# A change to a kernel

A Trainium2 kernel in raw Bass. Each change is traced through the code before it is run; then its result is given, and at the end why.

## The inputs

From the reference program:

~~~python
D_MODEL = 1024
BATCH = 1
SEQ = 256
DEPTH = 2
N_MIXERS = 2
MIX_WIDTH = D_MODEL
MEM_TOKENS = 256
MEM_HEADS = 4
MEM_WIDTH = MIX_WIDTH // 4
MEM_HEAD_DIM = MEM_WIDTH // MEM_HEADS
MAIN_WIDTH = MIX_WIDTH - MEM_WIDTH
ML_HEADS = 4
ML_HEAD_DIM = MAIN_WIDTH // ML_HEADS
ML_CHUNK = 64
CONV_WIDTH = 4
MLA_HEADS = 6
MLA_NOPE = 128
MLA_ROPE = 64
MLA_QK = MLA_NOPE + MLA_ROPE
MLA_V = MAIN_WIDTH // MLA_HEADS
Q_LORA = 384
KV_LORA = 128
ROPE_THETA = 10000.0
Q_BLOCK = 128
D_FF = 3584
N_EXPERTS = 8
TOP_K = 2
EPS = 1e-6
ML_IN = 4 * MAIN_WIDTH + 2 * ML_HEADS + MEM_WIDTH
MLA_IN = Q_LORA + KV_LORA + MLA_ROPE + MEM_WIDTH
kernel_name = "hybrid_mlstm_mla_memory_moe"
_drawn_inputs = setup_inputs
def setup_inputs(seed: int = 0) -> dict:
    key = jax.random.key(seed)
    ks = iter(jax.random.split(key, 48))
    f32 = jnp.float32
    nrm = lambda shape, fan_in: jax.random.normal(next(ks), shape, f32) * fan_in ** -0.5
    gain = lambda n: 1.0 + 0.02 * jax.random.normal(next(ks), (n,), f32)
    x = jax.random.normal(next(ks), (BATCH, SEQ, D_MODEL), f32)
    mem = jax.random.normal(next(ks), (BATCH, MEM_TOKENS, D_MODEL), f32)
    offset = jax.random.randint(next(ks), (BATCH, 1), 0, 1024, dtype=jnp.int32)
    positions = offset + jnp.arange(SEQ, dtype=jnp.int32)[None, :]
    return {
        "x": x, "mem": mem, "positions": positions,
        "mem_norm": gain(D_MODEL), "w_mem_kv": nrm((D_MODEL, 2 * MEM_WIDTH), D_MODEL),
        "ln_mix0": gain(D_MODEL), "w_in0": nrm((D_MODEL, ML_IN), D_MODEL),
        "conv_w0": nrm((CONV_WIDTH, 2 * MAIN_WIDTH), CONV_WIDTH),
        "b_i0": 0.1 * jax.random.normal(next(ks), (ML_HEADS,), f32),
        "b_f0": 3.0 + 0.1 * jax.random.normal(next(ks), (ML_HEADS,), f32),
        "h_norm0": gain(ML_HEAD_DIM), "mq_norm0": gain(MEM_HEAD_DIM), "mk_norm0": gain(MEM_HEAD_DIM),
        "w_out0": nrm((MIX_WIDTH, D_MODEL), MIX_WIDTH),
        "ln_ffn0": gain(D_MODEL), "w_gate0": nrm((D_MODEL, D_FF), D_MODEL),
        "w_up0": nrm((D_MODEL, D_FF), D_MODEL), "w_down0": nrm((D_FF, D_MODEL), D_FF),
        "ln_mix1": gain(D_MODEL), "w_in1": nrm((D_MODEL, MLA_IN), D_MODEL),
        "cq_norm1": gain(Q_LORA), "ckv_norm1": gain(KV_LORA),
        "w_uq1": nrm((Q_LORA, MLA_HEADS * MLA_QK), Q_LORA),
        "w_ukv1": nrm((KV_LORA, MLA_HEADS * (MLA_NOPE + MLA_V)), KV_LORA),
        "q_norm1": gain(MLA_QK), "k_norm1": gain(MLA_QK),
        "mq_norm1": gain(MEM_HEAD_DIM), "mk_norm1": gain(MEM_HEAD_DIM),
        "w_out1": nrm((MIX_WIDTH, D_MODEL), MIX_WIDTH),
        "ln_ffn1": gain(D_MODEL), "w_router1": nrm((D_MODEL, N_EXPERTS), D_MODEL),
        "we_gate1": nrm((N_EXPERTS, D_MODEL, D_FF), D_MODEL),
        "we_up1": nrm((N_EXPERTS, D_MODEL, D_FF), D_MODEL),
        "we_down1": nrm((N_EXPERTS, D_FF, D_MODEL), D_FF),
    }
def setup_inputs(seed=0):
    import zlib
    import numpy as np
    out = dict(_drawn_inputs(seed))
    spreads = {}
    factors = {'mem_norm': 3.296,
     'b_i0': 64.0,
     'mq_norm0': 8.0,
     'mk_norm0': 4.388,
     'ln_mix1': 3.004,
     'cq_norm1': 4.691,
     'ckv_norm1': 3.122,
     'q_norm1': 2.763,
     'k_norm1': 4.873,
     'mq_norm1': 8.0,
     'mk_norm1': 8.0,
     'ln_ffn1': 4.959}
    for name, (base, spread) in spreads.items():
        noise = np.random.default_rng([zlib.crc32(name.encode()), seed]).standard_normal(out[name].shape)
        drawn = base * np.exp(spread * noise) if base else spread * noise
        out[name] = __import__('jax').numpy.asarray(drawn.astype(out[name].dtype))
    for name, factor in factors.items():
        out[name] = (out[name] * factor).astype(out[name].dtype)
    return out
~~~

## The kernel

This version passes the check below. Parts that the changes do not touch are left out, as marked.

~~~python
from contextlib import ExitStack
import concourse.bass as bass
from concourse import mybir
F32 = mybir.dt.float32
F32R = mybir.dt.float32r
I32 = mybir.dt.int32
ALU = mybir.AluOpType
ACT = mybir.ActivationFunctionType
AX = mybir.AxisListType.X
P = 128
EPS = 1e-6
ROPE_THETA = 10000.0
# ... lines 13 to 32 left out
):
    _, S, D = x.shape
    TB = S // P
    KD = D // P
# ... lines 37 to 44 left out
    TAPS = conv_w0.shape[0]
# ... lines 46 to 60 left out
    with ExitStack() as ctx:
        sem_of = {}
        def sem(name):
            if name not in sem_of:
                sem_of[name] = ctx.enter_context(nc.semaphore(name))
            return sem_of[name]
        def sb(name, shape, dt=F32, scope=ctx):
            return scope.enter_context(nc.sbuf_tensor(name, shape, dt))
        B = [ctx.enter_context(nc.psum_tensor(f"bank{i}", [P, 512], F32)) for i in range(8)]
# ... lines 70 to 73 left out
        xT_hi = sb("xT_hi", [P, KD, S], F32R)
        xT_lo = sb("xT_lo", [P, KD, S], F32R)
        xr = sb("xr", [P, TB, D])
        ident = sb("ident", [P, P])
        ones = sb("ones", [P, P])
        upto = sb("upto", [P, 2, P])
        before = sb("before", [P, P])
        negmask = sb("negmask", [P, 3, P])
        iota = sb("iota", [P, P])
        earlier = sb("earlier", [P, NE, NE])
        gain_rows = sb("gain_rows", [P, P])
        gains = sb("gains", [P, P])
        conv_rows = sb("conv_rows", [TAPS * QKB, P])
# ... lines 87 to 89 left out
        w_router = sb("w_router", [P, KD, NE])
# ... lines 91 to 110 left out
        convw = sb("convw", [P, TAPS * QKB])
# ... lines 112 to 114 left out
        with part:
# ... lines 116 to 125 left out
            qk_in = sb("qk_in", [P, 2, QB, S + TAPS - 1], scope=part)
# ... lines 127 to 171 left out
        wr_wide = hnorm_bc[:, 0:2 * KD * NE]
# ... lines 173 to 185 left out
        def k_halves(w, c0, n):
            v = w.rearrange("(j k p) n -> j p k n", j=2, p=P)
            return [add_chunk((KD // 2, n), v[j, :, :, c0:c0 + n]) for j in range(2)]
        C_MEM = k_halves(w_mem_kv, 0, 2 * MEMW)[0]
        C_GM = k_halves(w_in0, 4 * MAIN, 2 * LH + MEMW)[0]
        C_QK = len(chunks)
        for t in range(8):
            k_halves(w_in0, t * 384, 384)
        C_V = C_QK + 8
        C_OUT0 = len(chunks)
# ... lines 196 to 216 left out
        UP, DOWN = (KD // 2, FC), (2, D)
# ... lines 218 to 223 left out
        def raw_piece(c, shape, half):
            k0, nk = pieces_of(shape)[half]
            return view(raw, c % RAW_SLOTS, shape)[:, k0:k0 + nk, :]
# ... lines 227 to 231 left out
        xT = (xT_hi, xT_lo)
# ... lines 233 to 238 left out
        N_EARLY = 2 * KD
# ... lines 240 to 244 left out
        three_banks = lambda t, tb: B[(6, 4, 0, 6, 4, 6)[t - TILE_UKV] + tb]
        q2 = [scr[:, 0:4, :].rearrange("p a b -> p (a b)")[:, i * H12 * ROPE:(i + 1) * H12 * ROPE].rearrange(
            "p (t h a d) -> p t h a d", t=TB, h=AH, a=2) for i in range(2)]
        last_pair = scr[:, 4:6, :].rearrange("p a b -> p (a b)")
        q_squares = [None, (last_pair[:, 0:384], last_pair[:, 384:768]),
                     (c1[:, 1, 0:384], flat3(c2[:, :, :])[:, 0:384])]
        k_squares = kT[:, :, :].rearrange("p h s -> p (h s)")
# ... lines 252 to 257 stand in the diff
            return sizes.get(c, UP)
        block = ctx.enter_context(nc.Block())
        @block.sync
        def _(sp):
            for t in range(TB):
                sp.dma_start(mem_rows[t], mem.rearrange("o (b p) d -> p (o b) d", p=P)[:, t, :]).then_inc(
                    sem(f"mem_here{t}"), 16)
            shape0, src0 = sizes[C_MEM], straight[C_MEM]
            for half, there in enumerate((sem("first_half_here"), raw_here[0])):
                k0, nk = pieces_of(shape0)[half]
                sp.dma_start(raw_piece(C_MEM, shape0, half), src0[:, k0:k0 + nk, :]).then_inc(there, 16)
# ... lines 269 to 301 left out
                def step(c, f, last=None, more=more):
                    for w in (gate, up):
                        for j in range(2):
                            fetch(c, UP, w(j, f), more)
                            c += 1
                    if last is not None:
                        for j in range(2):
                            fetch(c, DOWN, down(j, last), more)
                            c += 1
# ... lines 311 to 366 left out
        def _(pool):
            n = 0
            def step(ins):
                nonlocal n
                n += 1
                ins.then_inc(sem("pool_step"), 1)
# ... lines 373 to 379 left out
            fill(ident[:, :], 0.0, [[-1, P]], 0, 1, ALU.not_equal, 1.0)
# ... lines 381 to 396 left out
            step(pool.memset(qk_in[:, :, :, 0:TAPS - 1], 0.0))
# ... lines 398 to 448 left out
        def _(pe):
            def mm(o, a, b, start, stop, **kw):
                return pe.matmul(o, a, b, start=start, stop=stop, skip_group_check=True, **kw)
            def transpose_rows(src, nk, bank0=0, normed=None, after=None):
                for t in range(TB):
                    if after is not None:
                        pe.wait_ge(sem(after[0]), after[1] + t + 1)
                    if normed is not None:
                        pe.wait_ge(sem("rows_normed"), normed + t + 1)
                    for k in range(0, nk, 2):
                        for kk in (k, k + 1):
                            last = pe.transpose(B[bank0 + k // 2][:, (kk - k) * S + t * P:(kk - k) * S + (t + 1) * P],
                                                src(t, kk), ident[:, :])
                        if t == TB - 1:
                            last.then_inc(sem("xT_psum"), 1)
            def keep_busy(n, bank):
                for _ in range(n):
                    pe.transpose(B[bank][:, 0:P], ident[:, :], ident[:, :])
            tiles = [0]
            def columns(parts, n, bank, ready=None, between=None, rows_first=False, turn_order=(1, 2, 3, 4), inside=None,
# ... lines 469 to 475 left out
                for j, (c, shape, ks) in enumerate(parts):
                    if j == 1 and between:
                        between()
                    if rows_first and j == len(parts) - 1:
                        pe.wait_ge(lo_ready, 2 * c + 2)
                        for tb in range(TB):
                            for half, (k0, nk) in enumerate(pieces_of(shape)):
                                w = [split_piece(x, c, shape, half) for x in wS]
                                for i, k in enumerate(ks[k0:k0 + nk]):
# ... lines 485 to 489 left out
                                elif half == 1:
                                    last.then_inc(sem("first_rows"), 1)
                        continue
                    for half, (k0, nk) in enumerate(pieces_of(shape)):
                        if ready is not None:
                            pe.wait_ge(sem("xT_ready"), ready + turn_order[ks[k0] // 2])
                        pe.wait_ge(lo_ready, 2 * c + half + 1)
                        w = [split_piece(x, c, shape, half) for x in wS]
                        for i, k in enumerate(ks[k0:k0 + nk]):
# ... lines 499 to 531 left out
            def full(c, n):
                return [(c, (KD // 2, n), range(0, 4)), (c + 1, (KD // 2, n), range(4, 8))]
            pe.wait_ge(sem("ident_ready"), 1)
            keep_busy(12, 6)
            for t in range(TB):
                pe.wait_ge(sem(f"mem_here{t}"), 16)
                for k in range(KD):
                    last = pe.transpose(B[k // 2][:, (k % 2) * S + t * P:(k % 2) * S + (t + 1) * P],
                                        mem_rows[t][:, k * P:(k + 1) * P], ident[:, :])
                    if t == TB - 1 and k % 2:
                        last.then_inc(sem("xT_psum"), 1)
                if t == 0:
                    pe.wait_ge(sem("early_rows_here"), 16 * len(EARLY))
                    pe.transpose(B[4][:, 0:N_EARLY], gain_rows[0:N_EARLY, :], ident[0:N_EARLY, 0:N_EARLY]).then_inc(
                        sem("gains_psum"), 1)
            keep_busy(28, 5)
            def x_turned():
                pe.wait_ge(sem("gains_ready"), 1)
                transpose_rows(lambda t, k: xr[:, t, k * P:(k + 1) * P], KD, bank0=4, normed=0)
# ... lines 551 to 554 left out
            def rest_turned():
                pe.wait_ge(sem("rows_here"), 16 * N_ROW_DMAS)
                pe.transpose(B[2][:, 0:P], gain_rows[:, :], ident[:, :])
                pe.transpose(B[3][:, 0:TAPS * QKB], conv_rows[:, :], ident[0:TAPS * QKB, 0:TAPS * QKB]).then_inc(
                    sem("gains_psum"), 1)
            def gates_turned():
                pe.wait_ge(sem("tile_evacuated"), 1)
                for g in range(2):
                    for t in range(TB):
                        last = pe.transpose(B[6][0:LH, g * S + t * P:g * S + (t + 1) * P],
                                            gm[:, t, g * LH:(g + 1) * LH], ident[:, :])
                last.then_inc(sem("gates_psum"), 1)
                for pair in range(2):
                    for t in range(TB):
                        last = pe.transpose(B[7][:, pair * S + t * P:pair * S + (t + 1) * P],
                                            gm[:, t, 2 * LH + pair * P:2 * LH + (pair + 1) * P], ident[:, :])
                last.then_inc(sem("qmT_psum"), 1)
            def keys_turned():
                pe.wait_ge(sem("km_normed"), 1)
                for pair in range(2):
                    for t in range(TB):
                        last = pe.transpose(B[4][:, pair * S + t * P:pair * S + (t + 1) * P],
                                            km[:, t, pair * P:(pair + 1) * P], ident[:, :])
                last.then_inc(sem("kmT_psum"), 1)
            def peaks():
                pe.wait_ge(sem("gate_rows_ready"), 1)
                for g, row in enumerate((3, 5)):
                    for t in range(TB):
                        last = pe.transpose(B[5][:, (g * TB + t) * LH:(g * TB + t + 1) * LH],
                                            gr[:, row, t * P:(t + 1) * P], ident[0:LH, 0:LH])
# ... lines 585 to 589 left out
            for t in range(4):
# ... lines 591 to 594 left out
                for j in range(2):
                    c = C_QK + 2 * t + j
                    for half in range(2):
                        pe.wait_ge(lo_ready, 2 * c + half + 1)
                        w = [split_piece(x, c, (4, 384), half) for x in wS]
                        for q in range(QB):
                            dst = B[2 * (t % 2) + q // 2][:, (q % 2) * S:(q % 2 + 1) * S]
                            for i in range(2):
                                k = 4 * j + 2 * half + i
                                for a, b in TERMS:
                                    last = mm(dst, w[a][:, i, q * P:(q + 1) * P], xT[b][:, k, :],
                                              start=(k == 0 and q % 2 == 0 and (a, b) == (0, 0)),
                                              stop=(k == KD - 1 and (a, b) == TERMS[-1]))
# ... lines 608 to 625 left out
            def mem_turned(layer):
                for hd in range(MH):
                    pe.wait_ge(sem("mem_probs"), MH * layer + hd + 1)
                    for t in range(TB):
                        for mb in range(2):
                            last = pe.transpose(B[hd][:, (t * 2 + mb) * P:(t * 2 + mb + 1) * P],
                                                pm(t, hd)[:, mb * P:(mb + 1) * P], ident[:, :])
# ... lines 633 to 663 left out
                    mm(bank[:, S:S + LD + 1], decay[:, hd, P:S], vA[:, 0, hd, 0:LD + 1], True, False)
                    mm(bank[:, S:S + LD + 1], decay[:, hd, S:S + P], vA[:, 1, hd, 0:LD + 1], False, True).then_inc(
                        sem("mnum_psum"), 1)
            pe.wait_ge(sem("decay_exp"), LH)
            proj(full(C_V, 384), 384, between=lambda: mem_scores(0, kmTs_0))
            pe.wait_ge(sem("kmT_ready"), 1)
            proj(full(C_V + 2, 384), 384, between=lambda: mem_turned(0))
# ... lines 671 to 681 stand in the diff
            proj(full(C_OUT0 + 2, 512), 512, ready=8, rows_first=True, inside=lambda: block_turned(0))
            def ffn_piece(c, j, which, tb):
                w = [split_piece(x, c + j // 2, UP, j % 2) for x in wS]
                for i in range(2):
                    k = 2 * j + i
                    for a, b in TERMS:
                        last = mm(B[2 * which + tb][:, :], xT[a][:, k, tb * P:(tb + 1) * P], w[b][:, i, :],
                                  start=(k == 0 and (a, b) == (0, 0)), stop=(k == KD - 1 and (a, b) == TERMS[-1]))
# ... lines 690 to 698 left out
            def act_turned(n):
                pe.wait_ge(sem("act_done"), n + 1)
                for q in range(FB):
                    for tb in range(TB):
                        last = pe.transpose(B[2 + q // 2][:, (q % 2) * S + tb * P:(q % 2) * S + (tb + 1) * P],
                                            act_f[:, tb * FC + q * P:tb * FC + (q + 1) * P], ident[:, :])
# ... lines 705 to 712 left out
                    for t in range(TB):
                        for half in range(2):
                            for a, b in TERMS:
                                last = mm(B[4 + 2 * t + half][:, :], aT[a][:, j, t * P:(t + 1) * P],
                                          w[b][:, 0, half * 512:(half + 1) * 512],
                                          start=(start and j == 0 and (a, b) == (0, 0)), stop=False)
                    last.then_inc(piece_used, 1)
# ... lines 720 to 726 stand in the diff
                        last.then_inc(piece_used, 1)
                    elif j == 1:
                        block_turned(1)
            ffn_in(C_FFN + 2, 1, 0)
            def ffn_step(i, n, start, middle=None):
                c, more = C_FFN + 4, 6 * i
                pe.wait_ge(sem("silu_done"), n + 1)
# ... lines 734 to 737 left out
            def last_turned():
                pe.wait_ge(sem("silu_done"), NF)
                pe.wait_ge(sem("act_done"), NF)
                for tb in range(TB):
                    for q in range(FB):
                        last = pe.transpose(B[tb][:, q * P:(q + 1) * P], act_f[:, tb * FC + q * P:tb * FC + (q + 1) * P],
                                            ident[:, :])
# ... lines 745 to 763 left out
            transpose_rows(lambda t, k: h[:, t, k * P:(k + 1) * P], KD, after=("rows_added", TB))
# ... lines 765 to 774 left out
            for pair in range(2):
                for t in range(TB):
                    last = pe.transpose(B[2][:, pair * S + t * P:pair * S + (t + 1) * P],
                                        c2[:, t, ROPE + pair * P:ROPE + (pair + 1) * P], ident[:, :])
# ... lines 779 to 782 left out
            def heads_turned(src, b, dst):
                for hd in (2 * b, 2 * b + 1):
                    for t in range(TB):
                        last = pe.transpose(dst[:, (hd % 2) * S + t * P:(hd % 2) * S + (t + 1) * P],
                                            src[:, t, hd, 0:NOPE], ident[:, :])
                last.then_inc(sem("headsT_psum"), 1)
            def pair_turned(src, j, dst):
                for t in range(TB):
                    last = pe.transpose(dst[:, t * P:(t + 1) * P],
                                        src[:, t, 2 * j:2 * j + 2, :].rearrange("p h d -> p (h d)"), ident[:, :])
# ... lines 793 to 818 left out
            def probs_turned(hd):
                pe.wait_ge(sem("probs_ready"), hd + 1)
                for i in range(3):
                    last = pe.transpose(B[4 + hd % 4][:, i * P:(i + 1) * P], scr[:, hd, i * P:(i + 1) * P], ident[:, :])
                last.then_inc(sem("pT_psum"), 1)
            def values(hd):
# ... lines 825 to 829 left out
                if hd % 2:
                    last.then_inc(sem("xT_psum"), 1)
            def mem_rows_turned():
                for kk in range(2):
                    for t in range(TB):
                        last = pe.transpose(B[3][:, kk * S + t * P:kk * S + (t + 1) * P],
                                            y[:, t, MAIN + kk * P:MAIN + (kk + 1) * P], ident[:, :])
                last.then_inc(sem("xT_psum"), 1)
# ... lines 838 to 871 left out
            for t in range(TB):
                pe.wait_ge(sem("rows_added"), 2 * TB + t + 1)
                for k in range(KD):
                    last = pe.transpose(B[2 * t + k // 4][:, (k % 4) * P:(k % 4 + 1) * P], h[:, t, k * P:(k + 1) * P], ident[:, :])
                    if k % 4 == 3:
                        last.then_inc(sem("router_psum"), 1)
            for t in range(TB):
                pe.wait_ge(sem("router_first"), t + 1)
                pe.wait_ge(sem("router_second"), t + 1)
                for k in range(KD):
                    last = mm(B[4 + t][:, 0:KD * NE], hT[t][:, k * P:(k + 1) * P], wr_wide[:, k * NE:(k + KD) * NE], k == 0, k == KD - 1)
# ... lines 883 to 891 left out
            def gather(u, rows):
                pe.wait_ge(sem("onehot_ready"), u + 1)
                for k in range(KD):
# ... lines 895 to 909 left out
            def turn_rows():
                for t in range(TB):
                    last = pe.transpose(B[3][:, t * P:(t + 1) * P], F(onehot[:, t, :]), ident[:, :])
                last.then_inc(sem("rows_turned"), 1)
            def gathered_turned(u):
                pe.wait_ge(sem("rows_gathered"), 16 * u)
                for k in range(KD):
                    last = pe.transpose(B[k // 4][:, (k % 4) * P:(k % 4 + 1) * P], xg[:, k * P:(k + 1) * P], ident[:, :])
                    if k % 4 == 3:
                        last.then_inc(sem("gather_psum"), 1)
            def e_in(c, which, more, gathered=None):
                for j in range(4):
# ... lines 922 to 925 left out
                    for i in range(2):
                        k = 2 * j + i
                        for a, b in TERMS:
                            last = mm(B[which][:, :], xT[a][:, k, 0:P], w[b][:, i, :],
                                      start=(k == 0 and (a, b) == (0, 0)), stop=(k == KD - 1 and (a, b) == TERMS[-1]))
                    last.then_inc(piece_used, 1)
            def e_turn(n):
                pe.wait_ge(sem("eact_done"), n + 1)
                for q in range(FB):
                    last = pe.transpose(B[2][:, q * P:(q + 1) * P], act_f[:, q * P:(q + 1) * P], ident[:, :])
                last.then_inc(sem("eaT_psum"), 1)
            def e_turn_halves(n):
                pe.wait_ge(sem("eact_done"), n + 1)
                for q in range(FB):
                    last = pe.transpose(B[(2, 6)[q // 2]][:, (q % 2) * P:(q % 2 + 1) * P], act_f[:, q * P:(q + 1) * P],
                                        ident[:, :])
# ... lines 942 to 1037 left out
        def _(act):
            steps = [0]
            def step(ins):
                steps[0] += 1
                ins.then_inc(sem("act_step"), 1)
            def settle():
                act.wait_ge(sem("act_step"), steps[0])
            done = [0]
            def split_high(p, shape, more=0, lap=0):
# ... lines 1047 to 1049 left out
                elif half == 0 or p == 2 * C_MEM + 1:
# ... lines 1051 to 1053 left out
                act.activation(split_piece(w_hi, c, shape, half), raw_piece(c, shape, half), ACT.Copy).then_inc(hi_ready, 1)
            def splits_to(p):
                while done[0] <= p:
                    split_high(done[0], shape_of(done[0] // 2))
                    done[0] += 1
# ... lines 1059 to 1072 left out
            def high_T(nk, base, gain, bank0=0, after=None, k0=0):
                for b in range(nk // 2):
                    act.wait_ge(sem("xT_psum"), base + b + 1)
                    if after is not None:
                        act.wait_ge(piece_used, after + b + 1)
                    for kk in range(2):
                        k = 2 * b + kk
                        ins = act.activation(xT_hi[:, k0 + k, :], B[bank0 + b][:, kk * S:(kk + 1) * S], ACT.Copy,
                                             scale=1.0 if gain is None else gains[:, gain + k:gain + k + 1])
                    ins.then_inc(sem("xT_hi_ready"), 1)
# ... lines 1083 to 1085 left out
            for name in EARLY:
                a, vec = rows[name]
                act.dma_start(gain_rows[a:a + KD, :], vec.rearrange("(k p) -> k p", p=P)).then_inc(
# ... lines 1089 to 1096 left out
            act.activation(gains[:, 0:N_EARLY], B[4][:, 0:N_EARLY], ACT.Copy).then_inc(sem("gains_ready"), 1)
# ... lines 1098 to 1100 left out
            high_T(4, 2, G["mem"] + 4, bank0=2, k0=4)
# ... lines 1102 to 1107 left out
            high_T(KD, 4, G["mix0"], bank0=4, after=0)
# ... lines 1109 to 1111 left out
            for t in range(TB):
                act.activation(vm[:, t, :], B[t][:, MEMW:2 * MEMW], ACT.Copy, scale=stat[:, 4, t:t + 1]).then_inc(
# ... lines 1114 to 1116 left out
            for tb in range(TB):
                ins = act.activation(gm[:, tb, :], tile_bank(0, tb)[:, 0:264], ACT.Copy)
            ins.then_inc(sem("tile_evacuated"), 1)
            def qk_out(t):
# ... lines 1121 to 1123 left out
                for b in range(2):
                    n = min(2, QB - 2 * b)
                    act.activation(qk_in[:, t % 2, 2 * b:2 * b + n, TAPS - 1:],
                                   B[2 * (t % 2) + b][:, 0:n * S].rearrange("p (q s) -> p q s", q=n), ACT.Copy)
                for q in range(QB):
                    b = QB * t + q
                    w = (TAPS - 1) * QKB + b
                    ins = act.activation(qkT[:, b, :], B[2 * (t % 2) + q // 2][:, (q % 2) * S:(q % 2 + 1) * S], ACT.Copy,
# ... lines 1132 to 1135 left out
            act.activation(gains[:, N_EARLY:P], B[2][:, N_EARLY:P], ACT.Copy).then_inc(sem("gains_ready"), 1)
            act.activation(convw[:, :], B[3][:, 0:TAPS * QKB], ACT.Copy).then_inc(sem("gains_ready"), 1)
# ... lines 1138 to 1140 left out
            settle()
# ... lines 1142 to 1149 left out
            act.activation(kmT[:, :, :].rearrange("p a s -> p (a s)"), B[4][:, :], ACT.Copy).then_inc(sem("kmT_ready"), 1)
# ... lines 1151 to 1156 left out
            splits_to(2 * C_V + 3)
            qk_out(3)
            splits_to(2 * C_V + 7)
# ... lines 1160 to 1168 left out
            def mem_turned(layer, pmT):
                for hd in range(MH):
                    act.wait_ge(sem("mem_pT_psum"), MH * layer + hd + 1)
                    act.activation(pmT(hd), by_block(B[hd][:, :]), ACT.Copy).then_inc(sem("mem_pT"), 1)
            def values_out(t):
                whole(C_V + 2 * t + 2)
                for tb in range(TB):
                    ins = act.activation(vA[:, tb, 2 * t:2 * t + 2, 0:LD],
                                         tile_bank(1 + t, tb)[:, 0:384].rearrange("p (h d) -> p h d", h=2), ACT.Copy)
                ins.then_inc(sem("tile_evacuated"), 1)
            def gates_out(t):
                if t == 0:
                    whole(C_V + 6)
                for tb in range(TB):
                    if t == 1 and tb == 0:
                        act.wait_ge(sem("first_rows"), 1)
                    if t == 1 and tb == 1:
                        whole(C_V + 8)
# ... lines 1187 to 1190 left out
            splits_to(2 * C_V + 9)
            mem_turned(0, pmT_0)
            splits_to(2 * C_V + 11)
# ... lines 1194 to 1197 left out
            splits_to(2 * C_V + 15)
            act.wait_ge(sem("mem_out_psum"), 1)
            splits_to(2 * C_OUT0)
# ... lines 1201 to 1208 left out
            splits_to(2 * C_OUT0 + 3)
            gates_out(1)
            high_T(KD, 8, None)
            splits_to(2 * C_OUT0 + 7)
# ... lines 1213 to 1219 left out
            act.wait_ge(sem("tile_evacuated"), copied(TILE_OUT0))
            for t in range(TB):
                half_sumsq(t, 0)
            for t in range(TB):
                act.wait_ge(sem("rows_added"), t + 1)
                half_sumsq(t, 1)
                for b in range(2):
# ... lines 1227 to 1234 stand in the diff
                act.wait_ge(piece_used, 2 * (c + more))
                if not isinstance(n, int) or n > 0:
                    act.wait_ge(sem("act_done"), n)
                for tb in range(TB):
                    ins = act.activation(silu_g[:, tb * FC:(tb + 1) * FC], B[tb][:, :], ACT.Silu,
                                         scale=stat[:, 4, 36 + tb:37 + tb])
                ins.then_inc(sem("silu_done"), 1)
            def high_act(n):
                for b in range(2):
                    act.wait_ge(sem("aT_psum"), 2 * n + b + 1)
                    ins = act.activation(aT_hi[:, 2 * b:2 * b + 2, :].rearrange("p q s -> p (q s)"), B[2 + b][:, :], ACT.Copy)
# ... lines 1246 to 1267 left out
            for tb in range(TB):
                act.wait_ge(sem("aT_psum"), 2 * (NF - 1) + tb + 1)
                act.activation(xT_hi[:, 0:FB, tb * P:(tb + 1) * P], B[tb][:, :].rearrange("p (q s) -> p q s", q=FB),
                               ACT.Copy).then_inc(sem("aT_hi_last"), 1)
# ... lines 1272 to 1274 left out
            high_T(KD, 16, G["mix1"])
# ... lines 1276 to 1278 left out
            for tb in range(TB):
                ins = act.activation(c1[:, tb, :], tile_bank(TILE_IN1, tb)[:, :], ACT.Copy,
# ... lines 1281 to 1292 left out
            for tb in range(TB):
                ins = act.activation(c2[:, tb, :], tile_bank(TILE_IN1 + 1, tb)[:, 0:320], ACT.Copy,
# ... lines 1295 to 1299 left out
            def ukv_out(i):
                whole(C_UKV + i + 1)
                for part_i, dst in ((0, kS), (1, vS)):
                    for tb in range(TB):
                        src = three_banks(TILE_UKV + i, tb)[:, :].rearrange("p (h d) -> p h d", h=2)
                        ins = act.activation(dst[:, tb, 2 * i:2 * i + 2, :], src[:, :, part_i * NOPE:(part_i + 1) * NOPE],
                                             ACT.Copy, scale=stat[:, 4, L0 + 2 + tb:L0 + 3 + tb])
                    ins.then_inc(sem("keys_copied" if part_i == 0 else "tile_evacuated"), 1)
            def uq_out(i):
                whole(C_UQ + i + 1)
                for tb in range(TB):
                    ins = act.activation(qS[:, tb, 2 * i:2 * i + 2, :].rearrange("p h d -> p (h d)"),
                                         three_banks(TILE_UQ + i, tb)[:, 0:384], ACT.Copy,
# ... lines 1313 to 1325 left out
            def turned(dst, src, n, **kw):
                act.wait_ge(sem("headsT_psum"), n)
                act.activation(dst, src, ACT.Copy, **kw).then_inc(sem("headsT_ready"), 1)
# ... lines 1329 to 1336 left out
            act.activation(qmT[:, :, :].rearrange("p a s -> p (a s)"), B[2][:, :], ACT.Copy).then_inc(sem("qmT_copied"), 1)
# ... lines 1338 to 1358 left out
            def probs_turned(hd):
                act.wait_ge(sem("pT_psum"), hd + 1)
                act.activation(pT[:, hd, :], B[4 + hd % 4][:, 0:384], ACT.Copy).then_inc(sem("pT_ready"), 1)
# ... lines 1362 to 1381 left out
            high_T(2, 22, None, bank0=3, k0=6)
# ... lines 1383 to 1385 left out
            high_T(2, 23, None, bank0=2)
            probs_exp(5)
            probs_turned(4)
            high_T(2, 24, None, bank0=3, k0=2)
# ... lines 1390 to 1392 left out
            high_T(2, 25, None, bank0=0, k0=4)
# ... lines 1394 to 1397 left out
            for t in range(TB):
                act.wait_ge(sem("router_psum"), 2 * t + 1)
                act.activation((act_f, silu_g)[t][:, 0:512], B[2 * t][:, :], ACT.Copy).then_inc(sem("router_first"), 1)
# ... lines 1401 to 1404 left out
            for t in range(TB):
                act.activation(xr[:, t, :], h[:, t, :], ACT.Copy).then_inc(sem("rows_kept"), 1)
            def gathered(u):
                for b in range(2):
                    act.wait_ge(sem("gather_psum"), 2 * u + b + 1)
                    for kk in range(4):
                        k = 4 * b + kk
                        ins = act.activation(xT_hi[:, k, 0:P], B[b][:, kk * P:(kk + 1) * P], ACT.Copy,
# ... lines 1413 to 1419 left out
            def e_high(n):
                act.wait_ge(sem("eaT_psum"), n + 1)
                act.activation(aT_hi[:, :, 0:P], B[2][:, :].rearrange("p (q s) -> p q s", q=FB), ACT.Copy).then_inc(
                    sem("eaT_hi"), 1)
            def keep_gate(u):
                act.wait_ge(sem("slots_known"), u + 1)
                act.activation(gslot[:, :], slot[:, 0:2], ACT.Copy).then_inc(sem("turned"), 1)
            def unit(u, last=False):
# ... lines 1428 to 1447 left out
                for b in range(2):
                    act.wait_ge(sem("eaT_half_psum"), 2 * u + b + 1)
                    act.activation(aT_hi[:, 2 * b:2 * b + 2, 0:P], B[(2, 6)[b]][:, 0:2 * P].rearrange("p (q s) -> p q s", q=2),
                                   ACT.Copy).then_inc(sem("eaT_half_hi"), 1)
# ... lines 1452 to 1457 left out
                if last:
                    act.wait_ge(sem("rows_turned"), u - (NE - 1) + 1)
                    act.activation(onehotT[:, :], B[3][:, 0:S], ACT.Copy).then_inc(sem("onehotT_ready"), 1)
# ... lines 1461 to 1465 left out
                for half in range(2):
                    if last and half:
                        act.wait_ge(piece_used, 2 * (C_MOE + FFN_CHUNKS + more))
                    act.activation((ys_hi if last else y_out)[:, half * 512:(half + 1) * 512], B[4 + half][:, :], ACT.Copy,
# ... lines 1470 to 1492 left out
        def _(dve):
            steps = [0]
            def step(ins):
                steps[0] += 1
                ins.then_inc(sem("dve_step"), 1)
            def settle():
                dve.wait_ge(sem("dve_step"), steps[0])
            def chain(ins):
                step(ins)
                settle()
# ... lines 1503 to 1508 left out
            def splits_to(p):
                while done[0] <= p:
                    split_low(done[0], shape_of(done[0] // 2))
                    done[0] += 1
# ... lines 1513 to 1535 left out
            def low_T(nk, base, gain, bank0=0, k0=0):
                for b in range(nk // 2):
                    dve.wait_ge(sem("xT_hi_ready"), base + b + 1)
                    for kk in range(2):
                        k = 2 * b + kk
                        ins = dve.scalar_tensor_tensor(
                            out=xT_lo[:, k0 + k, :], in0=B[bank0 + b][:, kk * S:(kk + 1) * S],
                            scalar=1.0 if gain is None else gains[:, gain + k:gain + k + 1],
                            in1=F(xT_hi[:, k0 + k, :]), op0=ALU.mult, op1=ALU.subtract)
                    ins.then_inc(sem("xT_ready"), 1)
            dve.wait_ge(sem("gains_ready"), 1)
            low_T(4, 0, G["mem"])
            splits_to(2 * C_MEM + 1)
            low_T(4, 2, G["mem"] + 4, bank0=2, k0=4)
# ... lines 1550 to 1557 left out
            low_T(KD, 4, G["mix0"], bank0=4)
# ... lines 1559 to 1589 left out
                              ALU.mult).then_inc(sem("km_normed"), 1)
            splits_to(2 * C_QK + 7)
            dve.wait_ge(sem("gate_ln"), 1)
            settle()
            chain(dve.tensor_tensor(gr[:, 2, :], gr[:, 2, :], gr[:, 1, :], ALU.subtract))
            dve.wait_ge(sem("consts_ready"), 1)
            chain(dve.memset(gr[:, 7, :], 1.0))
            chain(dve.tensor_tensor_scan(gr[:, 6, :], gr[:, 7, :], gr[:, 2, :], 0.0, ALU.mult, ALU.add))
# ... lines 1598 to 1604 stand in the diff
                        settle()
                    for q in range(QB):
                        b = QB * t + q
                        ins = dve.scalar_tensor_tensor(
                            out=qkT[:, b, :], in0=qk_in[:, t % 2, q, tap:tap + S],
                            scalar=convw[:, tap * QKB + b:tap * QKB + b + 1], in1=qkT[:, b, :],
                            op0=ALU.mult, op1=ALU.add)
                        if tap == 0 and q == QB - 1:
# ... lines 1613 to 1618 stand in the diff
            splits_to(2 * C_QK + 11)
            dve.wait_ge(sem("gate_cols_psum"), 1)
            chain(dve.tensor_copy(small[:, 0:2 * TB * LH], B[5][:, 0:2 * TB * LH]))
            conv(1)
            splits_to(2 * C_QK + 13)
            dve.wait_ge(sem("peak_psum"), 1)
            for hd in range(LH):
                peak = B[6 + hd // 2][:, (hd % 2) * S:(hd % 2 + 1) * S]
                step(dve.tensor_scalar(decay[:, hd, 0:S], peak, small[:, hd:hd + 1], 0.0, ALU.subtract, ALU.max))
# ... lines 1628 to 1634 stand in the diff
            dve.tensor_scalar(kmTs_0, kmT[:, :, :], small[:, 40:41], float(MD) ** -0.5, ALU.mult, ALU.mult).then_inc(
                sem("mem_ops_ready"), 1)
            for hd in range(LH):
# ... lines 1638 to 1644 stand in the diff
                    step(dve.tensor_reduce(msmall[:, 3, hd:hd + MH + 1:MH],
                                           B[hd][:, :].rearrange("p (t s) -> p t s", t=TB), AX, ALU.max))
                settle()
                dve.scalar_tensor_tensor(out=msmall[:, 1, :], in0=msmall[:, 3, :], scalar=-1.0, in1=msmall[:, 0, :],
                                         op0=ALU.mult, op1=ALU.mult).then_inc(sem("mem_bias"), 1)
            def mem_out(layer):
                dve.wait_ge(sem("mem_probs"), MH * (layer + 1))
                chain(dve.reciprocal(msmall[:, 3, :], msmall[:, 2, :]))
                dve.wait_ge(sem("mem_out_psum"), layer + 1)
                dve.tensor_tensor(
                    y[:, :, MAIN:].rearrange("p t (h d) -> p t h d", h=MH),
# ... lines 1656 to 1662 stand in the diff
            splits_to(2 * C_V + 13)
            for hd in range(LH):
                dve.wait_ge(sem("mscores_psum"), hd + 1)
                if hd == 0:
                    settle()
# ... lines 1668 to 1674 stand in the diff
                dve.wait_ge(sem("head_sumsq"), hd + 1)
                den = B[hd][:, LD:LD + S + 1:S]
                step(dve.tensor_scalar(small[:, 24 + hd:24 + hd + LH + 1:LH], den, -1.0, None, ALU.mult))
                settle()
                step(dve.tensor_tensor(rec[:, :, hd], small[:, 24 + hd:24 + hd + LH + 1:LH], den, ALU.max))
            settle()
            chain(dve.tensor_tensor(small[:, 16:24], small[:, 16:24], small[:, 8:16], ALU.max))
            chain(dve.reciprocal(small[:, 16:24], small[:, 16:24]))
# ... lines 1683 to 1692 left out
                                                  op1=ALU.mult))
            settle()
            def gated(half, t):
                if t:
                    dve.wait_ge(sem("tile_evacuated"), 4 + half)
                else:
                    dve.wait_ge(sem("gate_first"), half + 1)
# ... lines 1700 to 1712 stand in the diff
            for t in range(TB):
                step(dve.tensor_scalar(angle[:, 0, t, :], angle[:, 0, t, :], small[:, t:t + 1], None, ALU.mult))
            settle()
            for i, shift in ((2, 0.0), (3, 0.25)):
                chain(dve.tensor_scalar(angle[:, 1], angle[:, 0], INV_2PI, shift, ALU.mult, ALU.add))
                chain(dve.tensor_scalar(angle[:, 1], angle[:, 1], MAGIC, None, ALU.add))
                chain(dve.tensor_scalar(angle[:, 1], angle[:, 1], MAGIC, None, ALU.subtract))
# ... lines 1720 to 1727 left out
            for copy in range(2):
                ins = dve.tensor_tensor(wr_wide[:, copy * KD * NE:(copy + 1) * KD * NE].rearrange("p (k e) -> p k e", k=KD), w_router[:, :, :],
                                        gains[:, G["ffn1"]:G["ffn1"] + KD].unsqueeze(2).to_broadcast([P, KD, NE]), ALU.mult)
# ... lines 1731 to 1752 left out
            add_tile(TILE_OUT0, C_OUT0, 0)
            splits_to(2 * C_FFN + 3)
            def second_half_added(tb):
                if tb == 0:
                    first_rows[0] += 1
                    dve.wait_ge(sem("first_rows"), first_rows[0])
                else:
                    dve.wait_ge(piece_used, 2 * (C_OUT0 + 4))
# ... lines 1761 to 1773 stand in the diff
            second_half_added(1)
            low_block(0, 1)
            low_block(1, 0)
            low_block(1, 1)
            sums[0] += 2 * TB
            dve.wait_ge(sem("sumsq_ready"), sums[0])
            chain(dve.tensor_reduce(stat[:, 3, 36:36 + TB], stat[:, 0, 0:2 * TB].rearrange("p (t a) -> p t a", t=TB), AX,
# ... lines 1781 to 1818 left out
            for tb in range(TB):
                dve.wait_ge(sem("aT_hi_last"), tb + 1)
                dve.tensor_tensor(xT_lo[:, 0:FB, tb * P:(tb + 1) * P], B[tb][:, :].rearrange("p (q s) -> p q s", q=FB),
                                  F(xT_hi[:, 0:FB, tb * P:(tb + 1) * P]), ALU.subtract).then_inc(sem("aT_last"), 1)
# ... lines 1823 to 1834 left out
            low_T(KD, 16, G["mix1"])
# ... lines 1836 to 1849 left out
            low_T(4, 20, G["cq"])
# ... lines 1851 to 1870 left out
            def queries_rotated(heads, halves):
# ... lines 1872 to 1876 left out
                settle()
# ... lines 1878 to 1890 left out
            settle()
# ... lines 1892 to 1910 left out
            mem_max(1)
            for i in range(3):
                query_sums(i)
            settle()
# ... lines 1915 to 1947 left out
            low_T(2, 22, None, bank0=3, k0=6)
# ... lines 1949 to 1951 left out
            low_T(2, 23, None, bank0=2)
            probs_scaled(5)
            low_T(2, 24, None, bank0=3, k0=2)
            splits_to(2 * C_OUT1 + 3)
            splits_to(2 * C_OUT1 + 4)
            low_T(2, 25, None, bank0=0, k0=4)
# ... lines 1958 to 1964 left out
            def route(t):
# ... lines 1966 to 1972 left out
                settle()
# ... lines 1974 to 1980 left out
            settle()
# ... lines 1982 to 2002 left out
            def gate_weights():
# ... lines 2004 to 2009 left out
                settle()
# ... lines 2011 to 2013 left out
                settle()
                for n, src in enumerate((posc[:, 0:TB, :], rt[:, 5], rt[:, 12])):
                    step(dve.tensor_copy(tab[:, 0:NE, n, :].rearrange("p e t -> p t e"), src))
                settle()
# ... lines 2018 to 2027 left out
            def extra_units():
# ... lines 2029 to 2038 left out
                settle()
                for n in range(3):
                    step(dve.tensor_reduce(tab[:, NE:NE + NU_MAX, n, :], extra[:, n], AX, ALU.add))
                settle()
# ... lines 2043 to 2045 left out
            def gathered(u):
                for b in range(2):
                    dve.wait_ge(sem("gather_hi"), 2 * u + b + 1)
                    for kk in range(4):
                        k = 4 * b + kk
                        ins = dve.scalar_tensor_tensor(
                            out=xT_lo[:, k, 0:P], in0=B[b][:, kk * P:(kk + 1) * P],
                            scalar=gains[:, G["ffn1"] + k:G["ffn1"] + k + 1], in1=F(xT_hi[:, k, 0:P]),
# ... lines 2054 to 2178 left out
~~~

## The check

Each version is built for the chip and then run in the instruction-level simulator with its race detector on. The run must end, and the outputs must be finite and agree with the reference within bounds. A version can fail by a data race, a semaphore race, a deadlock, NaN or inf, wrong values, a read of memory that it has not written, or a refusal by the build. The simulator fills memory that was never written with NaN and refuses most reads of bytes that still belong to an earlier tile. The race detector takes semaphore waits and drains, with what follows from them, as order. Queue order serves between TensorE's matmuls and transposes, except in the row-tile case below; on another engine it does not order a compute instruction's write after an earlier compute instruction's read, whatever the distance. It also counts as data races, when nothing orders them, two engines on one PSUM bank and 32-partition quadrant, reads included; two matmuls from different row tiles of one tiling mode into one bank and quadrant; and two Pool instructions in which different Q7 cores both read or both write the same 16 partitions, the cores being counted from each operand's start partition. A wait on an engine's compute instruction covers its earlier compute instructions. Most reads of SBUF or PSUM bytes last written under another tensor's name are refused, padding included.

## Change 1, to the kernel above

~~~diff
--- before.py
+++ after.py
@@ -252,6 +252,7 @@
         mq_squares = qT[:, :, :].rearrange("p h s -> p (h s)")[:, 0:TB * MEMW]
         k_r = c2[:, :, 0:ROPE]
         tile_bank = lambda t, tb: B[4 + 2 * (t % 2) + tb]
+        h_bank = lambda t, k: B[2 if (t, k // 2) == (0, 1) else 2 * t + k // 4]
         def copied(t):
             return t + 1 if t <= TILE_OUT0 else t
         def shape_of(c):
@@ -671,11 +672,26 @@
             mem_sums(0, pmT_0, B[0])
             proj(full(C_V + 4, 384), 384, between=head_scores, late=head_sums)
             proj(full(C_V + 6, 384), 384, rows_first=True)
-            transpose_rows(lambda t, k: y[:, t, k * P:(k + 1) * P], KD, after=("y_ready", 0))
+            def y_turned(t, k):
+                return pe.transpose(B[k // 2][:, (k % 2) * S + t * P:(k % 2) * S + (t + 1) * P],
+                                    y[:, t, k * P:(k + 1) * P], ident[:, :])
+            pe.wait_ge(sem("y_gated"), 2)
+            for k in range(KD):
+                y_turned(0, k)
+            pe.wait_ge(sem("y_gated"), 3)
+            y_turned(1, 0)
+            y_turned(1, 1).then_inc(sem("xT_psum"), 1)
+            y_turned(1, 2)
+            y_turned(1, 6)
+            pe.wait_ge(sem("y_gated"), 4)
+            y_turned(1, 3).then_inc(sem("xT_psum"), 1)
+            y_turned(1, 4)
+            y_turned(1, 5).then_inc(sem("xT_psum"), 1)
+            y_turned(1, 7).then_inc(sem("xT_psum"), 1)
             def block_turned(t):
                 pe.wait_ge(sem("rows_added"), t + 1)
                 for k in range(KD):
-                    last = pe.transpose(B[2 * t + k // 4][:, (k % 4) * P:(k % 4 + 1) * P], h[:, t, k * P:(k + 1) * P], ident[:, :])
+                    last = pe.transpose(h_bank(t, k)[:, (k % 4) * P:(k % 4 + 1) * P], h[:, t, k * P:(k + 1) * P], ident[:, :])
                     if k % 4 == 3:
                         last.then_inc(sem("xT_psum"), 1)
             proj(full(C_OUT0, 512), 512, ready=8)
@@ -720,7 +736,9 @@
             pe.wait_ge(lo_ready, 2 * C_FFN + 4)
             for tb in range(TB):
                 for j in range(4):
-                    if j % 2 == 0:
+                    if (tb, j) == (0, 0):
+                        pe.wait_ge(sem("xT_lo_pair"), 1)
+                    elif j % 2 == 0 or (tb, j) == (0, 1):
                         pe.wait_ge(sem("xT_ready"), 12 + 2 * tb + j // 2 + 1)
                     last = ffn_piece(C_FFN, j, 0, tb)
                     if tb == TB - 1:
@@ -1227,8 +1245,10 @@
                     act.wait_ge(sem("xT_psum"), 12 + 2 * t + b + 1)
                     for kk in range(4):
                         k = 4 * b + kk
-                        ins = act.activation(xT_hi[:, k, t * P:(t + 1) * P], B[2 * t + b][:, kk * P:(kk + 1) * P], ACT.Copy,
+                        ins = act.activation(xT_hi[:, k, t * P:(t + 1) * P], h_bank(t, k)[:, kk * P:(kk + 1) * P], ACT.Copy,
                                              scale=gains[:, G["ffn0"] + k:G["ffn0"] + k + 1])
+                        if (t, k) == (0, 1):
+                            ins.then_inc(sem("xT_hi_pair"), 1)
                     ins.then_inc(sem("xT_hi_ready"), 1)
             rows_added[0] = TB
             def silu_gate(c, more, n):
@@ -1598,7 +1618,7 @@
             chain(dve.tensor_tensor(gr[:, 3, :], gr[:, 0, :], gr[:, 6, :], ALU.subtract))
             chain(dve.tensor_tensor_scan(gr[:, 4, :], gr[:, 7, :], gr[:, 3, :], 0.0, ALU.mult, ALU.max))
             dve.tensor_tensor(gr[:, 5, :], gr[:, 6, :], gr[:, 4, :], ALU.add).then_inc(sem("gate_m"), 1)
-            def conv(t):
+            def conv(t, behind_tap=()):
                 dve.wait_ge(sem("qk_copied"), t + 1)
                 for tap in range(TAPS - 2, -1, -1):
                     if tap < TAPS - 2:
@@ -1613,6 +1633,8 @@
                             ins.then_inc(sem("conv_done"), 1)
                         else:
                             step(ins)
+                    if tap and behind_tap:
+                        behind_tap[TAPS - 2 - tap]()
             splits_to(2 * C_QK + 9)
             dve.wait_ge(sem("gains_ready"), 3)
             conv(0)
@@ -1628,7 +1650,7 @@
                 dve.tensor_scalar(decay[:, hd, S:S + P], peak[:, P:S], small[:, LH + hd:LH + hd + 1], 0.0, ALU.subtract,
                                   ALU.max).then_inc(sem("decay_exp"), 1)
             splits_to(2 * C_QK + 15)
-            conv(2)
+            conv(2, (lambda: splits_to(2 * C_V), lambda: splits_to(2 * C_V + 1)))
             splits_to(2 * C_V + 3)
             chain(dve.tensor_tensor(small[:, 40:41], gains[:, G_MQ[0]:G_MQ[0] + 1], gains[:, G_MK[0]:G_MK[0] + 1], ALU.mult))
             dve.wait_ge(sem("kmT_ready"), 1)
@@ -1638,7 +1660,6 @@
                 dve.wait_ge(sem("decay_ready"), hd + 1)
                 diag = decay[:, hd, :].rearrange("p (b c) -> p b c", b=3)[:, 0:3:2, :]
                 step(dve.tensor_tensor(diag, diag, upto[:, :, :], ALU.mult))
-            conv(3)
             def mem_max(layer):
                 for hd in range(MH):
                     dve.wait_ge(sem("mem_scores"), MH * layer + hd + 1)
@@ -1656,7 +1677,10 @@
                     B[layer][:, :].rearrange("p (t h d) -> p t h d", t=TB, h=MH),
                     msmall[:, 3, :].rearrange("p (t h) -> p t h", t=TB).unsqueeze(3).to_broadcast([P, TB, MH, MD]),
                     ALU.mult).then_inc(sem("mem_added"), 1)
-            mem_max(0)
+            def memory_behind_tap():
+                splits_to(2 * C_V + 4)
+                mem_max(0)
+            conv(3, (memory_behind_tap, lambda: splits_to(2 * C_V + 5)))
             splits_to(2 * C_V + 9)
             splits_to(2 * C_V + 11)
             mem_out(0)
@@ -1668,7 +1692,7 @@
                 dve.scalar_tensor_tensor(out=decay[:, hd, :], in0=B[hd][:, 0:384], scalar=float(LD) ** -0.5,
                                          in1=decay[:, hd, :], op0=ALU.mult, op1=ALU.mult).then_inc(
                     sem("mweights_ready"), 1)
-            splits_to(2 * C_V + 15)
+            splits_to(2 * C_OUT0)
             ogv = og[:, :, :].rearrange("p t (h d) -> p t h d", h=LH)
             rec = small[:, 16:24].rearrange("p (t h) -> p t h", t=TB)
             for hd in range(LH):
@@ -1700,13 +1724,11 @@
                 cols = slice(384 * half, 384 * half + 384)
                 return dve.tensor_tensor(y[:, t, cols], y[:, t, cols], og[:, t, cols], ALU.mult)
             for t in range(TB):
-                step(gated(0, t))
-            splits_to(2 * C_OUT0)
-            settle()
-            for t in range(TB):
-                gated(1, t).then_inc(sem("y_ready"), 1)
+                gated(0, t).then_inc(sem("y_gated"), 1)
+                gated(1, t).then_inc(sem("y_gated"), 1)
+            low_T(2, 8, None)
             splits_to(2 * C_OUT0 + 1)
-            low_T(KD, 8, None)
+            low_T(6, 9, None, bank0=1, k0=2)
             splits_to(2 * C_OUT0 + 7)
             dve.wait_ge(sem("tables_here"), 16 * 4)
             chain(dve.tensor_copy(small[:, 0:TB], pos_i[:, :]))
@@ -1761,13 +1783,20 @@
                 dve.tensor_tensor(h[:, tb, 512:1024], tile_bank(TILE_OUT0 + 1, tb)[:, :], h[:, tb, 512:1024],
                                   ALU.add).then_inc(sem("rows_added"), 1)
             def low_block(t, b):
-                dve.wait_ge(sem("xT_hi_ready"), 12 + 2 * t + b + 1)
+                if (t, b) != (0, 0):
+                    dve.wait_ge(sem("xT_hi_ready"), 12 + 2 * t + b + 1)
                 for kk in range(4):
                     k = 4 * b + kk
+                    if (t, k) == (0, 0):
+                        dve.wait_ge(sem("xT_hi_pair"), 1)
+                    if (t, k) == (0, 2):
+                        dve.wait_ge(sem("xT_hi_ready"), 13)
                     ins = dve.scalar_tensor_tensor(
-                        out=xT_lo[:, k, t * P:(t + 1) * P], in0=B[2 * t + b][:, kk * P:(kk + 1) * P],
+                        out=xT_lo[:, k, t * P:(t + 1) * P], in0=h_bank(t, k)[:, kk * P:(kk + 1) * P],
                         scalar=gains[:, G["ffn0"] + k:G["ffn0"] + k + 1], in1=F(xT_hi[:, k, t * P:(t + 1) * P]),
                         op0=ALU.mult, op1=ALU.subtract)
+                    if (t, k) == (0, 1):
+                        ins.then_inc(sem("xT_lo_pair"), 1)
                 ins.then_inc(sem("xT_ready"), 1)
             second_half_added(0)
             low_block(0, 0)
~~~

### Trace

1. Hunks in order.
 - New `h_bank(t, k)`: `B[2]` for t=0, k=2,3, otherwise `B[2*t + k//4]`.
 - PE turns `y` through `y_turned` on `y_gated` 2, 3, 4 into `B[0..3]`, with four `xT_psum` increments. `block_turned` uses `h_bank`.
 - The FFN gate loop waits `xT_lo_pair` at (0,0) and `xT_ready` at (0,1).
 - ACT's h turn reads `h_bank` and raises `xT_hi_pair` at (0,1).
 - `conv` takes callbacks. `conv(2)` hosts splits 2*C_V and 2*C_V+1. `conv(3)` hosts split 2*C_V+4, `mem_max(0)` and split 2*C_V+5.
 - DVE's split of 2*C_OUT0 moves before the head loop.
 - The `gated` order changes and `low_T` is cut into 2 + 6.
 - `low_block(0,0)` waits on `xT_hi_pair`, then on `xT_hi_ready` 13, and raises `xT_lo_pair`.

2. `h_bank` by hand. For t=0: k=0,1 go to B[0] columns 0:256; k=2,3 to B[2] columns 256:512; k=4..7 to B[1]. For t=1: k=0..3 go to B[2] columns 0:512 and k=4..7 to B[3]. All three users slice by `k % 4`, or by `kk` with k=4b+kk, so writer and readers meet on the same columns. Does block 1 overwrite B[2] columns 256:512 while they are still being read? `block_turned(1)` follows piece (0,1). That piece now waits `xT_ready` 12+0+0+1 = 13. The 13th increment is on the k=3 instruction of `low_block(0,0)`, DVE's last read of B[2] there. DVE took k=2 after `xT_hi_ready` 13, which follows ACT's k=3 read. Both readers are finished before PE writes.

3. Is B[2] free when `block_turned(0)` writes it? Its last holder is the turned `y`, k=4,5, read by DVE for `xT_ready` 11. The first OUT0 projection waits `ready + turn_order`, up to 8+4=12, before the second one runs `block_turned(0)`. OUT0 tiles use `tile_bank`, banks 4 to 7. B[2] is free.

4. Bank sharing in the h turn. After `xT_hi_pair`, DVE reads B[0] for k=0,1 while ACT reads B[2] for k=2,3. After `xT_hi_ready` 13, DVE reads B[2] and ACT moves to B[1]. `low_block(0,1)` waits 14 before B[1]. Then `ffn_piece(C_FFN, 0, 0, 0)` writes B[0] after `xT_lo_pair`. ACT's two B[0] reads precede `xT_hi_pair` and DVE's two precede `xT_lo_pair`. No other t=0 data lies in B[0], because k=2,3 moved. The piece reads k=0,1 of `xT_hi` and `xT_lo`, both written by then. Piece (0,1) reads k=2,3 after 13; (0,2) waits 14; (1,0) waits 15 and writes B[1], whose readers ended at 14. This closes.

5. Can these waits cycle? PE at (0,0) needs DVE k=1, which needs ACT k=1, which needs `xT_psum` 13, raised by PE inside the preceding projection. `block_turned(1)` needs `rows_added` 2 from `second_half_added(1)`, which DVE reaches after `low_block(0,0)` and which waits for projection pieces that PE has already passed. No cycle.

6. Gating. DVE issues (0,0), (1,0), (0,1), (1,1), raising `y_gated` 1 to 4. PE at 2 reads all of y row block 0. Columns 768 up come from `mem_out(0)`, an earlier DVE instruction; the check counts a wait as covering earlier ones. At 3, y block 1 columns 0:384 are done: k=0,1,2. k=6 is a memory column. At 4, k=3,4,5,7. Each read is covered.

7. `xT_psum` starts at 8 (four for mem, four for x). `y_turned(1,1)` gives 9 with B[0] full; (1,3) gives 10 with B[1] holding k=2,3; (1,5) gives 11 for B[2]; (1,7) gives 12 for B[3], k=6 having been issued before. ACT's `high_T(KD, 8, None)` expects banks 0,1,2,3 in that order. After each increment PE never writes that bank again in the sequence: (1,2) and (1,6) touch B[1] and B[3], while ACT may only be in B[0]. No bank pair overlaps.

8. Does PE now write B[0..3] before the head results are read? The head outputs are consumed before the `settle()` ahead of `gated`, and ACT's head sums are behind `head_sumsq`. PE's first y transpose waits for `gated(1,0)`, later in DVE order. Closed for the printed readers.

9. `gated(1,0)` waits `gate_first` 2, from ACT's `gates_out(1)`, after ACT's `splits_to(2*C_OUT0+3)`. Before the change DVE likewise met this wait with low split 2*C_OUT0 done. The low split still precedes it: C_OUT0 = C_V+8, so `splits_to(2*C_OUT0)` is just one piece beyond 2*C_V+15. `gated(0,1)` waits `tile_evacuated` 4, and `gated(1,1)` waits 5. ACT supplies both without DVE's y work.

10. Can the earlier split of 2*C_OUT0 hang? ACT prints its high split after `mem_out_psum`; the head lines of ACT follow among those left out. DVE has issued `mem_out(0)` and all `mweights_ready` before its new split, so PE can finish `head_sums` and release pieces. The piece slot count is left out; nothing printed makes PE need the DVE head loop first.

11. `low_T(2,8,None)` waits `xT_hi_ready` 9 and reads B[0]. `low_T(6,9,None,bank0=1,k0=2)` waits 10, 11, 12 on B[1], B[2], B[3] and writes k=2..7. `xT_ready` becomes 9..12. The low split between them needs only the high piece 2*C_OUT0+1, which ACT made before `gates_out(1)`. PE may start k=0,1 while DVE writes other k rows: disjoint bytes.

12. Dropped `step`s on `gated(0,t)`: the step counter falls in program and semaphore alike, so later `settle()` calls stay exact. Later chained DVE instructions cover the gating ones.

13. `conv` callbacks. Taps run 2, 1, 0; indices 0 and 1 are called, and two callables are given. After tap 2 the QB steps are counted; the callback may add steps; tap 1 begins with `settle()`, which waits for all of them. So the read of `qkT` after its write stays ordered. Splits 2*C_V and 2*C_V+1 in `conv(2)` follow 2*C_QK+15 directly. ACT makes them before `qk_out(3)`; whether the left-out lines before them wait on `conv_done` 3 is not visible.

14. `mem_max(0)` inside `conv(3)`: it waits `mem_scores`, made by PE between chunks C_V and C_V+1. That needs low pieces 2*C_V and 2*C_V+1, finished before, and `mem_ops_ready`, also issued before. Banks B[0..3] held qk tiles; `conv(3)` starts after `qk_copied` 4. `mem_max` touches `msmall` only and `conv` touches `qk_in` and `qkT`. Pieces 2*C_V+4 and +5 are split high by `splits_to(2*C_V+7)` directly after `qk_out(3)`, which needs only earlier convolutions. A PE wait on `conv_done` 4 inside the left-out `mem_scores` would hang, but its operands `qmT` and `kmTs_0` need no convolution.

15. Weighing: no printed line yields a race, a miscount or a wrong bank. The riskiest new access is block 1's transpose into B[2] over k=2,3 of block 0, closed by the new `(tb, j) == (0, 1)` wait for `xT_ready` 13. The residual risk is a hang through left-out waits around `conv`. The forecast is a pass.

Verdict before the run: it passes the check (chance of passing: 84 in 100).

### Result

The version passed the check. It also gave the right result on a Trainium2 chip.

## Why change 1 passed

A near version failed with a data race:

~~~text
PsumBankConflict: PSUM bank conflict (core 0): DVE READ(bank0) and the earlier Activation READ(bank0) both use PSUM bank 0, partitions 0-31, and nothing orders them: the earlier instruction is Activation instruction #159 and engine DVE is only synchronized with Activation instructions through #157.
Prior Instruction I-5343 : ACT Activation out=[dt.float32r@xT_hi_set+768:[[2048, 128], [1, 128]]] in=[dt.float32@bank0_set+384:[[512, 128], [1, 128]], 0, dt.float32@gains_set+19:[[128, 128], [1, 1]], 0] func=ActivationFunctionType.Copy  update:S[xT_hi_ready]++1
[cut]
~~~

From that version to this one:

~~~diff
--- before.py
+++ after.py
@@ -253,4 +253,5 @@
         k_r = c2[:, :, 0:ROPE]
         tile_bank = lambda t, tb: B[4 + 2 * (t % 2) + tb]
+        h_bank = lambda t, k: B[2 if (t, k // 2) == (0, 1) else 2 * t + k // 4]
         def copied(t):
             return t + 1 if t <= TILE_OUT0 else t
@@ -691,5 +692,5 @@
                 pe.wait_ge(sem("rows_added"), t + 1)
                 for k in range(KD):
-                    last = pe.transpose(B[2 * t + k // 4][:, (k % 4) * P:(k % 4 + 1) * P], h[:, t, k * P:(k + 1) * P], ident[:, :])
+                    last = pe.transpose(h_bank(t, k)[:, (k % 4) * P:(k % 4 + 1) * P], h[:, t, k * P:(k + 1) * P], ident[:, :])
                     if k % 4 == 3:
                         last.then_inc(sem("xT_psum"), 1)
@@ -1245,5 +1246,5 @@
                     for kk in range(4):
                         k = 4 * b + kk
-                        ins = act.activation(xT_hi[:, k, t * P:(t + 1) * P], B[2 * t + b][:, kk * P:(kk + 1) * P], ACT.Copy,
+                        ins = act.activation(xT_hi[:, k, t * P:(t + 1) * P], h_bank(t, k)[:, kk * P:(kk + 1) * P], ACT.Copy,
                                              scale=gains[:, G["ffn0"] + k:G["ffn0"] + k + 1])
                         if (t, k) == (0, 1):
@@ -1792,5 +1793,5 @@
                         dve.wait_ge(sem("xT_hi_ready"), 13)
                     ins = dve.scalar_tensor_tensor(
-                        out=xT_lo[:, k, t * P:(t + 1) * P], in0=B[2 * t + b][:, kk * P:(kk + 1) * P],
+                        out=xT_lo[:, k, t * P:(t + 1) * P], in0=h_bank(t, k)[:, kk * P:(kk + 1) * P],
                         scalar=gains[:, G["ffn0"] + k:G["ffn0"] + k + 1], in1=F(xT_hi[:, k, t * P:(t + 1) * P]),
                         op0=ALU.mult, op1=ALU.subtract)
~~~

The easiest place to break is the early hand-over of half a block. DVE starts `low_block(0, 0)` on `xT_hi_pair`, which ACT raises at k=1, while ACT still has k=2 and k=3 to read. In this version `h_bank` sends k=0,1 of block 0 to B[0] and k=2,3 to B[2], so the two engines read different banks. DVE moves to B[2] only after `xT_hi_ready` 13, raised at ACT's k=3.

The near version kept `B[2 * t + b]`, so all four k values lay in B[0]. Its message names the ACT read at `bank0_set+384`, output `xT_hi_set+768`: that is k=3, t=0 (3 × 256 = 768, 3 × 128 = 384). DVE was synchronized through #157, two instructions earlier, so k=1, the one with `xT_hi_pair`. The DVE instruction is not named; it is likely the k=0 or k=1 read in `low_block(0, 0)`.

The deciding rule is in the check and the PSUM skill page: two engines on one bank and quadrant need order, reads against reads included.

Moving k=2,3 into B[2] puts them where block 1 goes. PE's wait at `(tb, j) == (0, 1)` for `xT_ready` 13 precedes `block_turned(1)` and protects them. It also delays the `xT_psum` 15 that ACT needs before reading B[2] for block 1.

The trace in hindsight. Step 4 decided it: "DVE reads B[0] for k=0,1 while ACT reads B[2] for k=2,3" is the exact separation that the near version lacks. Step 2 closed the reuse of B[2]. Step 15 ranked that reuse as the riskiest access, but the failure shown belongs to step 4.

One false claim: step 14, "`mem_max` touches `msmall` only". It also reads B[0] to B[3] through `B[hd][:, :]`; the result stands, because `conv` uses no PSUM.

Steps 8, 10, 13 and 14 rested partly on left-out lines: the head reads, the slot count, and the waits around `qk_out` and in the memory scores. The simulator pass settles that none of these gives a race or a hang there; the separate chip run gave the right result.

To carry over. When a consumer is released after part of a PSUM bank's contents, check that the first engine's remaining reads lie in another bank or quadrant, then check what frees the bank that the moved part now shares.
